# A change to a kernel

A Trainium2 kernel in Tile. Each change is traced through the code before it is run; then its result is given, and at the end why.

## The inputs

From the reference program:

~~~python
D_MODEL = 1024
BATCH = 1
SEQ = 512
DEPTH = 1
PLE_DIM = 256
MIX_WIDTH = D_MODEL
ATTN_WIDTH = MIX_WIDTH // 2
CONV_WIDTH = MIX_WIDTH - ATTN_WIDTH
V_DIM = 64
NOPE_DIM = 64
ROPE_DIM = 32
N_ATTN_HEADS = ATTN_WIDTH // V_DIM
Q_RANK = D_MODEL // 4
KV_RANK = D_MODEL // 4
N_CONV_GROUPS = 8
CONV_K = 3
IN_COLS = Q_RANK + KV_RANK + ROPE_DIM + 3 * CONV_WIDTH
D_FF = ((8 * D_MODEL // 3 + 255) // 256) * 256
ROPE_THETA = 10000.0
Q_BLOCK = 128
EPS = 1e-6
DEPTH_2 = 2
CHUNK = 64
N_MIXERS = 2
RET_HEADS = 4
RET_DK = D_MODEL // RET_HEADS
RET_DV = 2 * RET_DK
RET_QK = RET_HEADS * RET_DK
RET_VW = RET_HEADS * RET_DV
ROPE_BASE = 10000.0
ATT_HEADS = 16
ATT_DH = D_MODEL // ATT_HEADS
PAST_CHUNKS = 8
BAND_PAST = PAST_CHUNKS * CHUNK
BAND = (PAST_CHUNKS + 1) * CHUNK
MAX_REL = 256
REL_TABLE = MAX_REL + CHUNK
D_FF_2 = 4 * D_MODEL
_drawn_inputs = setup_inputs
def setup_inputs(seed=0):
    out = dict(first_inputs(seed))
    for name, value in second_inputs(seed + 1).items():
        if name != "x":
            out[name + "_2"] = value
    return out
def setup_inputs(seed=0):
    import zlib
    import numpy as np
    out = dict(_drawn_inputs(seed))
    spreads = {}
    factors = {'ple_norm': 3.065,
     'mix_norm_g_2': 4.024,
     'ret_gn_g_2': 8.0,
     'att_rel_bias_2': 8.0,
     'mlp_norm_g_2': 3.259}
    for name, (base, spread) in spreads.items():
        noise = np.random.default_rng([zlib.crc32(name.encode()), seed]).standard_normal(out[name].shape)
        drawn = base * np.exp(spread * noise) if base else spread * noise
        out[name] = __import__('jax').numpy.asarray(drawn.astype(out[name].dtype))
    for name, factor in factors.items():
        out[name] = (out[name] * factor).astype(out[name].dtype)
    return out
~~~

## The kernel

This version passes the check below.

~~~python
from contextlib import ExitStack
import concourse.bass as bass
import concourse.tile as tile
from concourse import mybir
from concourse._compat import with_exitstack
F32 = mybir.dt.float32
F32R = mybir.dt.float32r
I32 = mybir.dt.int32
AF = mybir.ActivationFunctionType
ALU = mybir.AluOpType
AX = mybir.AxisListType
P = 128
T = 512
NT = T // P
D = 1024
KT = D // P
EPS = 1e-6
HW = 80
N_E = (18, 8)
W_OUT = (5, 1, 4, 10, 12)
DOWN = (12, 1, 3, 10, 12)
HC = 200
HE = 60
WARM = 12
CONV = (0, 10, 10, 10, 10, 10, 10)
PER = (12, 14, 12, 14, 12, 13, 12, 12, 12)
OUT = (5, 3)
LAT = (6,6,12,6,8,5,2)
HID = (5, 5)
N_RET = (10, 8)
N_MLP = ((10, 8), (10, 8))
N_CH = (16, 8)
GG = (9, 7, 6)
FIN = (9, 7)
CO = (1, 6)
PER2 = (10,) * 16 + (4,)
HR = 1
BIG = 1.0e30
MAGIC = 12582912.0
INV2PI = (0.15911865234375, 3.628432750701904e-05, 6.4192136051133275e-09, 1.4246381851990009e-12)
GAINS = [
    ("mix_pre", 8), ("q_norm", 2), ("kv_norm", 2), ("conv_w", 12), ("attn_gn", 4), ("conv_gn", 4),
    ("mix_post", 8), ("ffn_pre", 8), ("ffn_post", 8), ("ple", 8), ("mix0", 8), ("mix1", 8),
    ("ret_gn", 16), ("mlp0", 8), ("mlp1", 8), ("final", 8),
]
GOFF = {}
_n = 0
for _name, _cnt in GAINS:
    GOFF[_name] = _n
    _n += _cnt
NGAIN = _n
@with_exitstack
def kernel_body(
    ctx: ExitStack,
    tc: tile.TileContext,
    xT, pT, pos, gains, ident_c, trig_c, causal_c, rope_c, decay_c, strips,
    w_lat, w_in, w_uqk, w_uv, w_oa, w_oc, w_gu, w_gate, w_up, w_down, w_ple_proj, w_pg, w_ple_gate,
    r_qkg, r_v, r_out, a_qk, a_v, a_out, m_w1, m_w2,
    outT,
):
    nc = tc.nc
    act, dve, pe, sp = nc.scalar, nc.vector, nc.tensor, nc.sync
    const = ctx.enter_context(tc.tile_pool(name="const", bufs=1))
    wpool = ctx.enter_context(tc.tile_pool(name="wpool", bufs=3))
    ppool = ctx.enter_context(tc.tile_pool(name="ppool", bufs=22))
    tpool = ctx.enter_context(tc.tile_pool(name="tpool", bufs=8))
    spool = ctx.enter_context(tc.tile_pool(name="spool", bufs=2))
    dpool = ctx.enter_context(tc.tile_pool(name="dpool", bufs=1, space=bass.MemoryType.DRAM))
    psum = ctx.enter_context(tc.tile_pool(name="psum", bufs=8, space=bass.MemoryType.PSUM))
    ctx.enter_context(tc.manual_schedule(engines={mybir.EngineType.PE}))
    def pair():
        return ppool.tile([P, 2, T], F32R, tag="p", name="pair")
    def tmp(dt=F32):
        return tpool.tile([P, T], dt, tag="t", name="tmp")
    def bank(n=T):
        return psum.tile([P, n], F32, tag="b", name="bank")
    def small(n=NT, dt=F32, tag="sm"):
        return spool.tile([P, n], dt, tag=tag, name="small", bufs=12)
    def f32(ap):
        return ap.bitcast(F32)
    def g_(name, i):
        c = GOFF[name] + i
        return gn[:, c:c + 1]
    def mul(out, a, b):
        dve.tensor_tensor(out=out, in0=a, in1=b, op=ALU.mult)
    def add(out, a, b):
        dve.tensor_tensor(out=out, in0=a, in1=b, op=ALU.add)
    def sub(out, a, b):
        dve.tensor_tensor(out=out, in0=a, in1=b, op=ALU.subtract)
    def copy(out, a):
        act.activation(out, a, AF.Copy)
    def split(dst, src, rows=slice(0, P)):
        copy(dst[rows, 0, :], src[rows, :])
        sub(dst[rows, 1, :], src[rows, :], f32(dst[rows, 0, :]))
    def split_gain(src, gain, dst=None, tok=slice(0, T)):
        dst = pair() if dst is None else dst
        act.activation(dst[:, 0, tok], src[:, tok], AF.Copy, scale=gain)
        dve.scalar_tensor_tensor(out=dst[:, 1, tok], in0=src[:, tok], scalar=gain, in1=f32(dst[:, 0, tok]),
                                 op0=ALU.mult, op1=ALU.subtract)
        return dst
    def apply_norm(dst, src, gain, r):
        dve.scalar_tensor_tensor(out=dst, in0=src, scalar=gain, in1=r, op0=ALU.mult, op1=ALU.mult)
    def weight_tiles(pool=None):
        raw = wpool.tile([P, 8 * P], F32, tag="wr", name="wr")
        return [raw] + [(pool or wpool).tile([P, 8 * P], F32R, tag=t, name=t) for t in ("wh", "wl")]
    def load_weights(t, src, c):
        raw, hi, lo = t
        sp.dma_start(raw[:, c], src[:, c])
        with tc.high_priority(offset=HW):
            copy(hi[:, c], raw[:, c])
            nc.gpsimd.tensor_tensor(out=lo[:, c], in0=raw[:, c], in1=f32(hi[:, c]), op=ALU.subtract)
    def weights(src, n=8 * P):
        t = weight_tiles()
        load_weights(t, src, slice(0, n))
        return t[1:]
    def rows(src, mt, k0=0, nk=8):
        return src[mt * P:(mt + 1) * P, k0 * P:(k0 + nk) * P]
    def mm3(out, ah, al, bh, bl, start, stop):
        pe.matmul(out, lhsT=ah, rhs=bh, start=start, stop=False)
        pe.matmul(out, lhsT=al, rhs=bh, start=False, stop=False)
        pe.matmul(out, lhsT=ah, rhs=bl, start=False, stop=stop)
    ALL = slice(0, T)
    HALVES = (slice(0, T // 2), slice(T // 2, T))
    def units(out, w, cols, acts, start=True, stop=True, tok=ALL):
        hi, lo = w
        n = len(acts)
        for i, (c, a) in enumerate(zip(cols, acts)):
            mm3(out[:, tok], hi[:, c:c + P], lo[:, c:c + P], a[:, 0, tok], a[:, 1, tok],
                start and i == 0, stop and i == n - 1)
            if i < n - 1:
                yield
    def load4(src, n, acts=None, prepare=None, start=0, pool=None):
        out = []
        for kk in range(start, start + n):
            w = weight_tiles(pool)
            for k in range(2):
                load_weights(w, src[kk * P:(kk + 1) * P, :], slice(k * T, (k + 1) * T))
                if prepare is not None:
                    acts.append(prepare(2 * kk + k))
            out.append(w[1:])
        return out
    def units4(outs, src, acts, prepare=None, loaded=None, tok=ALL, pool=None):
        loaded = [] if loaded is None else loaded
        for kk in range(KT // 2):
            if kk == len(loaded):
                loaded += load4(src, 1, acts, prepare, kk, pool if kk < 3 else None)
            w = loaded[kk]
            for k in range(2):
                a = acts[2 * kk + k]
                for m in range(4):
                    c = slice(k * T + m * P, k * T + (m + 1) * P)
                    mm3(outs[m][:, tok], w[0][:, c], w[1][:, c], a[:, 0, tok], a[:, 1, tok],
                        kk + k == 0, kk == KT // 2 - 1 and k == 1)
                    yield
    def units_tok(outs, src, r0, acts):
        nk = len(acts)
        for kk in range(nk // 2):
            w = weights(src[(r0 + kk) * P:(r0 + kk + 1) * P, :])
            for t in range(NT):
                ts = slice(t * P, (t + 1) * P)
                for k in range(2):
                    a = acts[2 * kk + k]
                    c = slice(k * T, (k + 1) * T)
                    mm3(outs[t], a[:, 0, ts], a[:, 1, ts], w[0][:, c], w[1][:, c],
                        kk + k == 0, 2 * kk + k == nk - 1)
                    if 2 * kk + k < nk - 1 or t < NT - 1:
                        yield
    def pull(gen, n):
        for _ in range(n):
            next(gen, None)
    def drain(gen):
        for _ in gen:
            pass
    K8 = [k * P for k in range(KT)]
    class Norm:
        def __init__(self, n, t0=0, nt=NT, acc=None):
            self.n, self.nt = n, nt
            self.tok = slice(t0 * P, (t0 + nt) * P)
            self.acc, self.r, self.col = acc, None, None
            self.waiting = []
        def square(self, src):
            w = self.nt * P
            if self.acc is None:
                self.acc = tmp()[:, :w]
                act.activation(self.acc, src, AF.Square)
            else:
                t = tmp()[:, :w]
                act.activation(t, src, AF.Square)
                add(self.acc, self.acc, t)
        def column(self):
            ps = bank()
            for t in range(self.nt):
                ts = slice(t * P, (t + 1) * P)
                pe.transpose(ps[:, ts], self.acc[:, ts], ident)
            with tc.high_priority(offset=HC):
                self.root(ps)
        def root(self, ps):
            a, na, u, h, y, w = (small(dt=d, tag=g)[:, :self.nt] for d, g in ((F32, "sm"),) * 4 + ((I32, "smi"), (F32, "sm")))
            dve.tensor_reduce(out=a, in_=ps.rearrange("p (t f) -> p t f", f=P)[:, :self.nt, :], op=ALU.add, axis=AX.X)
            dve.tensor_scalar(a, a, 1.0 / self.n, EPS, ALU.mult, ALU.add)
            dve.tensor_scalar(y, a.bitcast(I32), -0.5, 1595932665.0, ALU.mult, ALU.add)
            dve.tensor_scalar(na, a, -0.703952253, None, ALU.mult)
            y = y.bitcast(F32)
            mul(u, y, y)
            mul(u, u, na)
            dve.scalar_tensor_tensor(out=y, in0=u, scalar=0.703952253 * 2.38924456, in1=y, op0=ALU.add, op1=ALU.mult)
            mul(u, y, y)
            mul(h, u, a)
            dve.tensor_scalar(w, y, 0.375, None, ALU.mult)
            dve.scalar_tensor_tensor(out=h, in0=h, scalar=-10.0 / 3.0, in1=h, op0=ALU.add, op1=ALU.mult)
            dve.scalar_tensor_tensor(out=w, in0=h, scalar=5.0, in1=w, op0=ALU.add, op1=ALU.mult)
            self.col = w
        def spread(self, sbuf=True):
            ps = bank()[:, :self.nt * P]
            for t in range(self.nt):
                pe.transpose(ps[:, t * P:(t + 1) * P], self.col[:, t:t + 1].to_broadcast([P, P]), ident)
            self.r = ps
            if sbuf:
                self.r = spool.tile([P, T], F32, tag="rb", name="rb", bufs=3)
                with tc.high_priority(offset=HC):
                    copy(self.r, ps)
            for f in self.waiting:
                f()
        def then(self, f):
            if self.r is None:
                self.waiting.append(f)
            else:
                f()
        def run(self, gen, a=10, b=8):
            pull(gen, a)
            self.column()
            pull(gen, b)
            self.spread()
    class SplitNorm:
        def __init__(self, n):
            self.whole = Norm(n)
        def square(self, src):
            self.whole.square(src)
        def fold(self):
            acc = self.whole.acc
            self.halves = [Norm(self.whole.n, t, 2, acc[:, t * P:(t + 2) * P]) for t in (0, 2)]
    class Head:
        def __init__(self, qp, kp, rws, strip, scale, vps, c, done, on_act=False, stacked=0):
            self.on_act, self.stacked = on_act, stacked
            self.qp, self.kp, self.rws, self.strip, self.scale = qp, kp, rws, strip, scale
            self.vps, self.c, self.done = vps, c, done
            self.mx, self.sm, self.rs = small(), small(), small()
            self.s = {}
            self.pt = None
        def scores(self, i):
            n = (i + 1) * P
            qs = slice(i * P, n)
            ps = bank()
            qp, kp, rws, col = self.qp, self.kp, self.rws, slice(i, i + 1)
            if self.stacked:
                e = self.stacked - 1
                pe.matmul(ps[:, :n], lhsT=qp[:, e, qs], rhs=kp[0][:, e, :n], start=True, stop=False)
                pe.matmul(ps[:, :n], lhsT=qp[rws, e, qs], rhs=kp[1][rws, :n], start=False, stop=True)
            else:
                mm3(ps[:, :n], qp[rws, 0, qs], qp[rws, 1, qs], kp[rws, 0, :n], kp[rws, 1, :n], True, True)
            s = self.s[i] = tmp()
            dve.tensor_tensor_reduce(out=s[:, :n], in0=ps[:, :n], in1=self.strip[:, T - n:T], scale=-self.scale,
                                     scalar=3.0e38, op0=ALU.add, op1=ALU.min, accum_out=self.mx[:, col])
            act.activation(s[:, :n], s[:, :n], AF.Exp, bias=self.mx[:, col], scale=-1.0,
                           accum_out=self.sm[:, col])
            dve.reciprocal(self.rs[:, col], self.sm[:, col])
            if self.on_act:
                act.activation(s[:, :n], s[:, :n], AF.Copy, scale=self.rs[:, col])
            else:
                dve.tensor_scalar(s[:, :n], s[:, :n], self.rs[:, col], None, ALU.mult)
        def turn(self, i, ptp):
            if self.pt is None:
                self.pt = [ptp.tile([P, NT, T], F32R, tag=f"pt{e}", name="pt") for e in range(2)]
            pt, s = bank(), self.s.pop(i)
            for j in range(i + 1):
                pe.transpose(pt[:, j * P:(j + 1) * P], s[:, j * P:(j + 1) * P], ident)
            ptv = pt.rearrange("p (j n) -> p j n", j=NT)[:, :i + 1, :]
            dh, dl = (t[:, :i + 1, i * P:(i + 1) * P] for t in self.pt)
            copy(dh, ptv)
            sub(dl, ptv, f32(dh))
        def pv(self):
            po = bank()
            for j in range(NT):
                v = self.vps[j][:, self.c:self.c + P]
                both = (po[:, j * P:], v, self.pt[0][:, j, j * P:])
                one = (po[:64, j * P:], v[:, :64], self.pt[1][:, j, j * P:])
                for o, a, b in (both, one) if j < NT - 1 else (one, both):
                    pe.matmul(o, lhsT=a, rhs=b, start=j == 0 and a is v, stop=j == NT - 1 and a is v)
            self.done(po)
    def join(dst, po):
        t = tmp()
        copy(t[:64, :], po[64:, :])
        add(dst, po[:64, :], t[:64, :])
    def value_tile(pool, ps, col=None):
        if pool is None:
            v = pair().rearrange("p e t -> p (e t)")
        else:
            v = pool.tile([P, 2 * T], F32R, tag="v", name="v", bufs=4)
        v4 = v.rearrange("p (h e d) -> p h e d", e=2, d=64)
        s3 = ps.rearrange("p (h d) -> p h d", d=64)
        if col is None:
            copy(v4[:, :, 0, :], s3)
            sub(v4[:, :, 1, :], s3, f32(v4[:, :, 0, :]))
        else:
            act.activation(v4[:, :, 0, :], s3, AF.Copy, scale=col)
            dve.scalar_tensor_tensor(out=v4[:, :, 1, :], in0=s3, scalar=col, in1=f32(v4[:, :, 0, :]),
                                     op0=ALU.mult, op1=ALU.subtract)
        return v
    def attention(n, head, fill, per, ptp, last):
        prev = None
        for h in range(n + 1):
            cur = head(h) if h < n else None
            if cur:
                cur.scores(3)
                pull(fill, 2)
                cur.scores(2)
            else:
                pull(fill, last)
            if prev:
                prev.pv()
            if cur:
                pull(fill, 1)
                cur.scores(1)
                cur.scores(0)
                pull(fill, per(h) - 5)
                cur.turn(3, ptp)
                pull(fill, 1)
                cur.turn(2, ptp)
                pull(fill, 1)
                cur.turn(1, ptp)
                cur.turn(0, ptp)
            prev = cur
    gn = const.tile([P, NGAIN], F32, name="gn", tag="gn")
    xs = []
    for kt in range(KT):
        t = const.tile([P, T], F32, name=f"x{kt}", tag=f"x{kt}")
        xs.append(t)
    warm = tmp().bitcast(mybir.dt.bfloat16)[:, :T]
    dve.memset(warm, 0.0)
    copy(small(1), warm[:, 0:1])
    ident = const.tile([P, P], F32, name="ident", tag="ident")
    pp, es, n_e, es_t = [], [], Norm(D), []
    def embed_load():
        for k in range(2):
            pr = pair()
            raw = tmp()
            act.dma_start(raw, pT[k * P:(k + 1) * P, :])
            split(pr, raw)
            pp.append(pr)
    def embed(n):
        for mt in range(len(es), len(es) + n):
            if mt % 2 == 0:
                w = weights(w_ple_proj[(mt // 4) * P:(mt // 4 + 1) * P, mt % 4 * 2 * P:(mt % 4 + 2) * 2 * P], 4 * P)
            ps = bank()
            yield from units(ps, w, K8[:2] if mt % 2 == 0 else K8[2:4], pp)
            y = f32(es_t[mt // 2][:, mt % 2, :])
            with tc.high_priority(offset=HE):
                copy(y, ps)
            es.append(y)
            if mt >= 6:
                n_e.square(y)
            yield
    ys, ys_t, mixed = [], [], []
    n_post = SplitNorm(D)
    with tc.tile_pool(name="m1", bufs=1) as m1, tc.tile_pool(name="pt1", bufs=1) as ptp:
        tcst = m1.tile([P, 1], F32, name="tcst", tag="tcst")
        posi = m1.tile([P, 64], I32, name="posi", tag="posi")
        causal = m1.tile([P, T], F32, name="causal", tag="causal")
        n_x = Norm(D)
        hn = []
        nc.gpsimd.dma_start(gn, gains)
        act.dma_start(xs[0], xT[:P, :])
        def first_in(kt):
            if kt > 0:
                sp.dma_start(xs[kt], xT[kt * P:(kt + 1) * P, :])
            if kt == 3:
                sp.dma_start(tcst, trig_c)
                sp.dma_start(posi, pos)
                sp.dma_start(ident, ident_c)
            if kt == KT - 1:
                sp.dma_start(causal, causal_c)
            return split_gain(xs[kt], g_("mix_pre", kt))
        ps = bank()
        for _ in range(WARM):
            pe.matmul(ps, lhsT=warm[:, 0:P], rhs=warm, start=True, stop=True)
        lat_ps = [bank() for _ in range(4)]
        drain(units4(lat_ps, w_lat, hn, first_in))
        for kt in range(KT):
            n_x.square(xs[kt])
        trig = m1.tile([P, T], F32, name="trig", tag="trig")
        def angles():
            posf, ang, k_, fr, acc, al = (m1.tile([P, 64], F32, name=f"a{i}", tag=f"a{i}") for i in range(6))
            ah = m1.tile([P, 64], F32R, name="ah", tag="ah")
            sc = m1.tile([P, 3, 64], F32, name="sc", tag="sc")
            dve.tensor_copy(posf, posi)
            dve.tensor_scalar(ang, posf, tcst[:, 0:1], None, ALU.mult)
            dve.tensor_copy(ah, ang)
            sub(al, ang, f32(ah))
            first = True
            for a, ns in ((f32(ah), 4), (al, 3)):
                for c in INV2PI[:ns]:
                    dve.tensor_scalar(k_, a, c, MAGIC, ALU.mult, ALU.add)
                    dve.tensor_scalar(k_, k_, MAGIC, None, ALU.subtract)
                    t = acc if first else fr
                    dve.scalar_tensor_tensor(out=t, in0=a, scalar=c, in1=k_, op0=ALU.mult, op1=ALU.subtract)
                    if not first:
                        add(acc, acc, fr)
                    first = False
            for i, off in enumerate((0.25, 0.5, 0.0)):
                dve.tensor_scalar(fr, acc, off, None, ALU.add)
                dve.tensor_scalar(k_, fr, MAGIC, None, ALU.add)
                dve.tensor_scalar(k_, k_, MAGIC, None, ALU.subtract)
                sub(sc[:, i, :], fr, k_)
            act.activation(sc, sc, AF.Sin, scale=6.2831850)
            hbm = dpool.tile([8, 16, 3, 64], F32, name="hbm", tag="hbm")
            nc.gpsimd.dma_start(hbm.rearrange("b f i n -> (b f) i n"), sc)
            for q, i in enumerate((0, 0, 1, 2) * 2):
                r0 = 16 * q
                nc.gpsimd.dma_start(trig[r0:r0 + 16, :].rearrange("f (b n) -> f b n", b=8),
                                    hbm[:, :, i, :].rearrange("b f n -> f b n"))
        angles()
        keys = [[pair(), pair()] for _ in range(2)]
        krs, conv, late, vps = [], [], [], []
        n_conv = Norm(512)
        def rotated_keys(i):
            for e, rw in enumerate((slice(64, 128), slice(0, 64))):
                split(keys[i][e], krs[0], rw)
        def first_fill():
            w = weights(rows(w_in, 0))
            ps = bank()
            yield from units(ps, w, K8, hn)
            def key_rope(ps=ps):
                z, z2 = tmp(), tmp()
                kr = m1.tile([P, T], F32, name="kr", tag="kr")
                mul(z, ps, n_x.r)
                mul(z, z, trig)
                copy(z2[0:32, :], z[32:64, :])
                add(kr[0:32, :], z[0:32, :], z2[0:32, :])
                for r0 in (32, 64, 96):
                    copy(kr[r0:r0 + 32, :], kr[0:32, :])
                krs.append(kr)
                rotated_keys(0)
            late.append(key_rope)
            yield
            for c in range(4):
                zz = []
                for part in (1, 2, 0):
                    w = weights(rows(w_in, 1 + 4 * part + c))
                    ps = bank()
                    yield from units(ps, w, K8, hn)
                    def gate(ps=ps, part=part, c=c, zz=zz):
                        if part == 1:
                            zz.append(tmp())
                            copy(zz[0], ps)
                        elif part == 2:
                            u = zz[0]
                            mul(u, ps, u)
                            mul(u, u, r_sq)
                            y = m1.tile([P, T], F32, name=f"conv{c}", tag=f"conv{c}")
                            conv.append(y)
                            dve.tensor_scalar(y, u, g_("conv_w", c), None, ALU.mult)
                            for k in (1, 2):
                                dve.scalar_tensor_tensor(out=y[:, k:], in0=u[:, :T - k],
                                                         scalar=g_("conv_w", 4 * k + c), in1=y[:, k:],
                                                         op0=ALU.mult, op1=ALU.add)
                        else:
                            y = conv[c]
                            mul(y, ps, y)
                            mul(y, y, n_x.r)
                            n_conv.square(y)
                    if vps:
                        gate()
                    else:
                        late.append(gate)
                    yield
        fill = first_fill()
        lat = {}
        n_lat = [Norm(256), Norm(256)]
        zs = []
        def latents():
            for m in range(4):
                z = tmp()
                mul(z, lat_ps[m], n_x.r)
                n_lat[m // 2].square(z)
                zs.append(z)
        n_x.then(latents)
        n_x.run(fill, *LAT[:2])
        pull(fill, LAT[2])
        n_lat[0].column()
        n_lat[1].column()
        pull(fill, LAT[3])
        for i in (1, 0):
            n_lat[i].spread()
            nm = ("q_norm", "kv_norm")[i]
            lat[nm] = []
            for j in range(2):
                t = tmp()
                apply_norm(t, zs[2 * i + j], g_(nm, j), n_lat[i].r)
                pr = pair()
                split(pr, t)
                lat[nm].append(pr)
        r_sq = m1.tile([P, T], F32, name="r_sq", tag="r_sq")
        mul(r_sq, n_x.r, n_x.r)
        late.pop(0)()
        pull(fill, LAT[4])
        att = [m1.tile([P, T], F32, name=f"att{i}", tag=f"att{i}") for i in range(4)]
        wq = [None]
        qs = {}
        n_att = Norm(512)
        def project(h):
            if h == 2:
                rotated_keys(1)
            if h % 2 == 0:
                wq[0] = weights(w_uqk[(h // 2) * P:(h // 2 + 1) * P, :], 6 * P)
                ps = bank()
                yield from units(ps, wq[0], K8[:2], lat["kv_norm"])
                for e in range(2):
                    rw = slice(64 * e, 64 * e + 64)
                    k = keys[h // 2 % 2][e]
                    copy(k[rw, 0, :], ps[rw, :])
                    sub(k[rw, 1, :], ps[rw, :], f32(k[rw, 0, :]))
                yield
            ps = bank()
            yield from units(ps, wq[0], K8[2:4] if h % 2 == 0 else K8[4:6], lat["q_norm"])
            raw = tmp()
            nope, turned = (slice(0, 64), slice(64, 128))[::1 if h % 2 == 0 else -1]
            copy(raw[nope, :], ps[nope, :])
            mul(raw[turned, :], ps[turned, :], trig[turned, :])
            qs[h] = pair()
            split(qs[h], raw)
            yield
        def conv_out():
            for mt in range(KT):
                if mt % 2 == 0:
                    w = weights(rows(w_oc, mt // 2))
                    ys_t.append(pair())
                ps = bank()
                yield from units(ps, w, K8[mt % 2 * 4:mt % 2 * 4 + 4], mixed)
                ys.append(f32(ys_t[-1][:, mt % 2, :]))
                n_conv.then(lambda y=ys[-1], ps=ps: mul(y, ps, n_conv.r))
                yield
        def mixer_fill():
            for h in range(1, 7):
                yield from project(h)
                if h == 6:
                    embed_load()
                for _ in range(CONV[h]):
                    next(fill, None)
                    yield
            yield from fill
            es_t.append(pair())
            for c in range(4):
                mixed.append(split_gain(conv[c], g_("conv_gn", c)))
            yield from embed(2)
            yield from project(7)
            co = conv_out()
            for _ in range(CO[0]):
                next(co)
                yield
            n_conv.column()
            for _ in range(CO[1]):
                next(co)
                yield
            n_conv.spread()
            yield from co
        def mla_head(h):
            def done(po):
                join(att[h // 2][64 * (h % 2):64 * (h % 2) + 64, :], po)
                if h % 2:
                    n_att.square(att[h // 2])
            return Head(qs.pop(h), keys[h // 2 % 2][h % 2], slice(0, P), causal, 96 ** -0.5, vps, h * P, done, True)
        first = project(0)
        pull(first, 2)
        banks = [bank() for _ in range(NT)]
        values = units_tok(banks, w_uv, 0, lat["kv_norm"])
        pull(values, LAT[6])
        drain(first)
        drain(values)
        vps += [value_tile(None, ps) for ps in banks]
        for f in late:
            f()
        pull(fill, LAT[5])
        mf = mixer_fill()
        attention(8, mla_head, mf, lambda h: PER[h], ptp, PER[8])
        pull(mf, OUT[0])
        n_att.column()
        drain(mf)
        heads = []
        for i in range(4):
            heads.append(split_gain(att[i], g_("attn_gn", i)))
        def out_unit(mt, ps, w, tok):
            yield from units(ps, w, K8[mt % 2 * 4:mt % 2 * 4 + 4], heads, tok=tok)
            def evacuate():
                y, t = ys[mt][:, tok], tmp()[:, tok]
                mul(t, ps[:, tok], n_att.r[:, tok])
                add(y, y, t)
                (n_post if tok == ALL else n_post.halves[HALVES.index(tok)]).square(y)
            n_att.then(evacuate)
            yield
        def att_out():
            for mt in range(5):
                if mt % 2 == 0:
                    w = weights(rows(w_oa, mt // 2))
                yield from out_unit(mt, bank(), w, ALL)
            ws = [w] + [weights(rows(w_oa, 3))] * 2
            ps3 = [bank() for _ in ws]
            n_post.fold()
            for tok in HALVES:
                for k in range(3):
                    yield from out_unit(5 + k, ps3[k], ws[k], tok)
        out = att_out()
        pull(out, OUT[1])
        n_att.spread()
        pull(out, 32 + W_OUT[0] - OUT[1])
        n_post.halves[0].column()
        drain(out)
    ff = tc.tile_pool(name="ff", bufs=3, reuse_waits="tile")
    ffp = ff.__enter__()
    def post_norm_add(norm, ys, gname, nxt):
        tok = norm.tok
        for mt in range(KT):
            t = tmp()
            apply_norm(t[:, tok], ys[mt][:, tok], g_(gname, mt), norm.r)
            add(xs[mt][:, tok], xs[mt][:, tok], t[:, tok])
            nxt(mt, tok)
    def boundary(norm, ys, gname, nxt, fill, counts, src, acts, loaded):
        a, b = norm.halves
        pull(fill, counts[1])
        a.spread(False)
        post_norm_add(a, ys, gname, nxt)
        pull(fill, counts[2])
        banks = [bank() for _ in range(4)]
        first = units4(banks, src, acts, loaded=loaded, tok=a.tok, pool=ffp)
        pull(first, counts[3])
        b.column()
        pull(first, counts[4])
        b.spread(False)
        post_norm_add(b, ys, gname, nxt)
        drain(first)
        drain(fill)
        return banks, units4(banks, src, acts, loaded=loaded, tok=b.tok)
    es_t += [pair(), pair()]
    hn = [pair() for _ in range(KT)]
    def ffn_in(mt, tok):
        split_gain(xs[mt], g_("ffn_pre", mt), hn[mt], tok)
    w4 = load4(w_gu, 1, pool=ffp)
    banks, rest = boundary(n_post, ys, "mix_post", ffn_in, embed(4), W_OUT, w_gu, hn, w4)
    n_x = Norm(D)
    for mt in range(KT):
        n_x.square(xs[mt])
    drain(rest)
    accs = []
    n_post = SplitNorm(D)
    for y in es:
        n_e.square(y)
    def hidden(hid, pg, pu):
        tg, tu = tmp(), tmp()
        mul(tg, pg, n_x.r)
        act.activation(tg, tg, AF.Silu)
        mul(tu, pu, n_x.r)
        mul(tu, tu, tg)
        pr = pair()
        split(pr, tu)
        hid.append(pr)
    def hidden_group(hid, tiles):
        for i in tiles:
            ps = []
            for src in (w_gate, w_up):
                w = weights(rows(src, i))
                ps.append(bank())
                yield from units(ps[-1], w, K8, hn)
                if src is w_up:
                    n_x.then(lambda ps=ps: hidden(hid, *ps))
                yield
    h0 = 0
    for nh in (8, 8, 6):
        hid = []
        if h0 == 0:
            for i in range(2):
                n_x.then(lambda i=i: hidden(hid, banks[i], banks[2 + i]))
            gen = hidden_group(hid, range(2, nh))
            n_x.run(gen, *HID)
            drain(gen)
        else:
            drain(hidden_group(hid, range(h0, h0 + nh)))
        last = h0 + nh == 22
        for mt in range(KT - 3 if last else KT):
            w = weights(rows(w_down, mt, h0, nh), nh * P)
            ps = bank()
            drain(units(ps, w, K8[:nh], hid))
            if h0 == 0:
                y = ffp.tile([P, T], F32, name=f"f{mt}", tag=f"f{mt}", bufs=1)
                copy(y, ps)
                accs.append(y)
            else:
                add(accs[mt], accs[mt], ps)
            if last:
                n_post.square(accs[mt])
        if last:
            ws = [weights(rows(w_down, mt, h0, nh), nh * P) for mt in range(KT - 3, KT)]
            ps3 = [bank() for _ in ws]
            n_post.fold()
            def down_last(norm):
                tok = norm.tok
                for mt in range(KT - 3, KT):
                    w, ps = ws[mt - KT + 3], ps3[mt - KT + 3]
                    yield from units(ps, w, K8[:nh], hid, tok=tok)
                    add(accs[mt][:, tok], accs[mt][:, tok], ps[:, tok])
                    norm.square(accs[mt][:, tok])
                    yield
            drain(down_last(n_post.halves[0]))
            second = down_last(n_post.halves[1])
            pull(second, DOWN[0])
            n_post.halves[0].column()
            drain(second)
        h0 += nh
    es_t.append(pair())
    hx = [pair() for _ in range(KT)]
    def ple_in(mt, tok):
        copy(hx[mt][:, 0, tok], xs[mt][:, tok])
        sub(hx[mt][:, 1, tok], xs[mt][:, tok], f32(hx[mt][:, 0, tok]))
    w4 = load4(w_pg, 1, pool=ffp)
    banks, rest = boundary(n_post, accs, "ffn_post", ple_in, embed(2), DOWN, w_pg, hx, w4)
    def embed_add(ps, mt):
        t = tmp()
        act.activation(t, ps, AF.Sigmoid)
        mul(t, t, es[mt])
        add(xs[mt], xs[mt], t)
    class Next:
        def __init__(self, gname):
            self.gname, self.norm, self.hn = gname, Norm(D), [None] * KT
        def take(self, mt):
            self.hn[mt] = split_gain(xs[mt], g_(self.gname, mt))
            self.norm.square(xs[mt])
    nx = Next("mix0")
    n_e.run(rest, *N_E)
    for mt in range(KT):
        apply_norm(es[mt], es[mt], g_("ple", mt), n_e.r)
    drain(rest)
    for mt in range(KT):
        if mt >= 4:
            w = weights(rows(w_ple_gate, mt - 4))
            banks.append(bank())
            drain(units(banks[mt], w, K8, hx))
        embed_add(banks[mt], mt)
        if mt > 0:
            nx.take(mt - 1)
    nx.take(KT - 1)
    ff.__exit__(None, None, None)
    def mlp(i, now, nxt):
        norm, hn = now.norm, now.hn
        def square_relu(hid, ps):
            t = tmp()
            mul(t, ps, norm.r)
            dve.scalar_tensor_tensor(out=t, in0=t, scalar=0.0, in1=t, op0=ALU.max, op1=ALU.mult)
            pr = pair()
            split(pr, t)
            hid.append(pr)
        def group(hid, grp):
            for j in range(8):
                w = weights(rows(m_w1, i * 32 + grp * 8 + j))
                ps = bank()
                yield from units(ps, w, K8, hn)
                norm.then(lambda ps=ps: square_relu(hid, ps))
                yield
        for grp in range(4):
            hid = []
            gen = group(hid, grp)
            if grp == 0:
                norm.run(gen, *N_MLP[i])
            drain(gen)
            ends = grp == 3 and nxt is None
            for mt in range(KT - 3 if ends else KT):
                w = weights(rows(m_w2, i * KT + mt, grp * 8))
                ps = bank()
                drain(units(ps, w, K8, hid))
                add(xs[mt], xs[mt], ps)
                if ends:
                    final.square(xs[mt])
                elif grp == 3:
                    nxt.take(mt)
            if ends:
                finish(hid, [weights(rows(m_w2, i * KT + mt, grp * 8)) for mt in range(KT - 3, KT)])
    final = SplitNorm(D)
    def finish(hid, ws):
        ps3 = [bank() for _ in ws]
        def product(norm):
            tok = norm.tok
            for w, ps, x in zip(ws, ps3, xs[KT - 3:]):
                yield from units(ps, w, K8, hid, tok=tok)
                add(x[:, tok], x[:, tok], ps[:, tok])
                norm.square(x[:, tok])
                yield
        def output(norm, out):
            tok = norm.tok
            norm.spread(False)
            if norm is b:
                r = tmp()[:, tok]
                copy(r, norm.r)
            for mt in range(KT):
                o = out[mt // 2][:, mt % 2, tok]
                if norm is a:
                    apply_norm(o, xs[mt][:, tok], g_("final", mt), norm.r)
                elif mt % 4 == 3:
                    nc.gpsimd.tensor_tensor(out=o, in0=o, in1=r, op=ALU.mult)
                else:
                    mul(o, o, norm.r)
                (sp, act)[mt % 2].dma_start(outT[mt * P:(mt + 1) * P, tok], o)
        final.fold()
        a, b = final.halves
        drain(product(a))
        second = product(b)
        pull(second, FIN[0])
        a.column()
        pull(second, FIN[1])
        out = [f32(pair()) for _ in range(KT // 2)]
        output(a, out)
        drain(second)
        b.column()
        for mt in range(KT):
            act.activation(out[mt // 2][:, mt % 2, b.tok], xs[mt][:, b.tok], AF.Copy, scale=g_("final", mt))
        output(b, out)
    with tc.tile_pool(name="m2", bufs=1, reuse_waits="tile") as m2:
        cs = []
        for i in range(2):
            t = m2.tile([P, T], F32, name=f"rc{i}", tag=f"rc{i}")
            act.dma_start(t, rope_c[i * P:(i + 1) * P, :])
            cs.append(t)
        norm, hn = nx.norm, nx.hn
        norm.then(lambda: [mul(t, t, norm.r) for t in cs])
        qks, decs = {}, {}
        def query_key(h):
            decs[h] = m2.tile([P, T], F32, name="dec", tag="dec", bufs=2)
            act.dma_start(decs[h], decay_c[h * P:(h + 1) * P, :])
            qks[h] = []
            for base in (0, 8):
                ps = []
                def turn(ps=ps):
                    t1, t2, t3 = tmp(), tmp(), tmp()
                    mul(t1, ps[0], cs[0])
                    mul(t2, ps[1], cs[1])
                    sub(t1, t1, t2)
                    mul(t2, ps[0], cs[1])
                    mul(t3, ps[1], cs[0])
                    add(t2, t2, t3)
                    for t in (t1, t2):
                        pr = pair()
                        split(pr, t)
                        qks[h].append(pr)
                for e in range(2):
                    w = weights(rows(r_qkg, base + 2 * h + e))
                    ps.append(bank())
                    yield from units(ps[e], w, K8, hn)
                    if e:
                        norm.then(turn)
                    yield
        def values(h):
            banks = [bank() for _ in range(NT)]
            drain(units_tok(banks, r_v, 4 * h, hn))
            vps = []
            for t in range(NT):
                v, s = tmp(), small(1, tag="s1")
                act.activation(v, banks[t], AF.Copy, scale=norm.col[:, t:t + 1], accum_out=s)
                dve.tensor_scalar(s, s, -1.0 / T, None, ALU.mult)
                pr = m2.tile([P, 2, T], F32R, tag="rv", name="rv", bufs=8)
                act.activation(pr[:, 0, :], v, AF.Identity, bias=s)
                dve.scalar_tensor_tensor(out=pr[:, 1, :], in0=v, scalar=s, in1=f32(pr[:, 0, :]),
                                         op0=ALU.add, op1=ALU.subtract)
                vps.append(pr)
            return vps
        def retain(h):
            qk = qks.pop(h)
            pts = []
            for j in range(NT):
                n = T - j * P
                ps = bank()
                ms = slice(j * P, (j + 1) * P)
                for k in range(2):
                    qp, kp = qk[k], qk[2 + k]
                    mm3(ps[:, :n], kp[:, 0, ms], kp[:, 1, ms], qp[:, 0, j * P:], qp[:, 1, j * P:],
                        k == 0, k == 1)
                t = tmp()
                mul(t[:, :n], ps[:, :n], decs[h][:, :n])
                pr = m2.tile([P, 2, T], F32R, tag="rv", name="rv", bufs=8)
                copy(pr[:, 0, :n], t[:, :n])
                sub(pr[:, 1, :n], t[:, :n], f32(pr[:, 0, :n]))
                pts.append(pr)
            return pts
        def outputs(vps, pts, gnorm):
            os_ = []
            for e in range(4):
                po = bank()
                es_ = slice(e * P, (e + 1) * P)
                for j in range(NT):
                    n = T - j * P
                    mm3(po[:, j * P:], vps[j][:, 0, es_], vps[j][:, 1, es_], pts[j][:, 0, :n],
                        pts[j][:, 1, :n], j == 0, j == NT - 1)
                if e % 2 == 0:
                    ot = pair()
                o = f32(ot[:, e % 2, :])
                copy(o, po)
                gnorm.square(po)
                os_.append(o)
            return os_
        def gates(h, gnorm, os_, ys):
            for e in range(4):
                w = weights(rows(r_qkg, 16 + 4 * h + e))
                ps = bank()
                yield from units(ps, w, K8, hn)
                t = tmp()
                mul(t, ps, norm.r)
                act.activation(t, t, AF.Silu)
                def finish(t=t, e=e):
                    mul(t, t, gnorm.r)
                    dve.scalar_tensor_tensor(out=t, in0=os_[e], scalar=g_("ret_gn", 4 * h + e), in1=t,
                                             op0=ALU.mult, op1=ALU.mult)
                    pr = pair()
                    split(pr, t)
                    ys.append(pr)
                gnorm.then(finish)
                yield
        nx = Next("mlp0")
        gen = query_key(0)
        norm.run(gen, *N_RET)
        drain(gen)
        for h in range(4):
            if h % 2 == 0:
                ys = []
            vps = values(h)
            pts = retain(h)
            gnorm, os_ = Norm(T), []
            gg = gates(h, gnorm, os_, ys)
            pull(gg, GG[0])
            os_ += outputs(vps, pts, gnorm)
            pull(gg, GG[1])
            gnorm.column()
            pull(gg, GG[2])
            gnorm.spread()
            drain(gg)
            if h < 3:
                drain(query_key(h + 1))
            if h % 2:
                for mt in range(KT):
                    w = weights(rows(r_out, mt, 4 * (h - 1)))
                    ps = bank()
                    drain(units(ps, w, K8, ys))
                    add(xs[mt], xs[mt], ps)
                    if h == 3:
                        nx.take(mt)
    now, nx = nx, Next("mix1")
    mlp(0, now, nx)
    with tc.tile_pool(name="m3", bufs=2, reuse_waits="tile") as m3, tc.tile_pool(name="pt3", bufs=1) as ptp:
        norm, hn = nx.norm, nx.hn
        outs, vv, qks = {}, {}, {}
        def values8(c):
            banks = [bank() for _ in range(NT)]
            yield from units_tok(banks, a_v, 4 * c, hn)
            norm.then(lambda: vv.update({c: [value_tile(m3, banks[t], norm.col[:, t:t + 1])
                                             for t in range(NT)]}))
            yield
        def project2(hp):
            qk = []
            for base, sc in ((0, 0.125), (8, 1.0)):
                w = weights(rows(a_qk, base + hp))
                ps = bank()
                yield from units(ps, w, K8, hn)
                t = tmp()
                dve.scalar_tensor_tensor(out=t, in0=ps, scalar=sc, in1=norm.r, op0=ALU.mult, op1=ALU.mult)
                pr = pair()
                for e in range(2):
                    here, there = (slice(0, 64), slice(64, 128))[::1 if e == 0 else -1]
                    copy(pr[here, e, :], t[here, :])
                    if base == 0:
                        sub(pr[there, e, :], t[here, :], f32(pr[here, e, :]))
                    else:
                        copy(pr[there, e, :], t[here, :])
                qk.append(pr)
                if base == 0:
                    yield
            kl = m3.tile([P, T], F32R, name="kl", tag="kl", bufs=3)
            for e in range(2):
                rw = slice(64 * e, 64 * e + 64)
                sub(kl[rw, :], t[rw, :], f32(pr[rw, e, :]))
            qks[hp] = qk[0], (qk[1], kl)
            yield
        nx = Next("mlp1")
        def output(pairs, final):
            for mt in range(KT):
                w = weights(rows(a_out, mt, pairs[0], len(pairs)), len(pairs) * P)
                ps = bank()
                yield from units(ps, w, K8, [outs[p] for p in pairs])
                add(xs[mt], xs[mt], ps)
                if final:
                    nx.take(mt)
                yield
        def chunk_fill():
            for hp in (2, 3, 4):
                yield from project2(hp)
            yield from values8(1)
            for hp in (5, 6, 7):
                yield from project2(hp)
            yield from output(range(5), False)
        otmp = {}
        def chunk_head(h):
            hp, e = h // 2, h % 2
            strip = m3.tile([P, T], F32, name="strip", tag="strip")
            act.dma_start(strip, strips[h * P:(h + 1) * P, :])
            rw = slice(64 * e, 64 * e + 64)
            def done(po):
                if e == 0:
                    otmp[hp] = tmp()
                join(otmp[hp][rw, :], po)
                if e == 1:
                    outs[hp] = pair()
                    split(outs[hp], otmp.pop(hp))
            return Head(*qks[hp], rw, strip, 1.0, vv[h // 8], (h % 8) * P, done, False, e + 1)
        gen = values8(0)
        norm.run(gen, *N_CH)
        drain(gen)
        for hp in range(2):
            drain(project2(hp))
        cf = chunk_fill()
        attention(16, chunk_head, cf, lambda h: PER2[h], ptp, PER2[16])
        drain(cf)
        drain(output(range(5, 8), True))
    mlp(1, nx, None)
_INS = ["xT", "pT", "pos", "gains", "ident_c", "trig_c", "causal_c", "rope_c", "decay_c", "strips",
        "w_lat", "w_in", "w_uqk", "w_uv", "w_oa", "w_oc", "w_gu", "w_gate", "w_up", "w_down", "w_ple_proj",
        "w_pg", "w_ple_gate",
        "r_qkg", "r_v", "r_out", "a_qk", "a_v", "a_out", "m_w1", "m_w2"]
def _constants():
    import numpy as np
    f32 = np.float32
    half = 16
    inv = (1.0 / np.power(f32(10000.0), np.arange(half, dtype=f32) / f32(half))).astype(f32)
    trig = np.tile(inv, 8).reshape(128, 1)
    p = np.arange(128)[:, None]
    u = np.arange(512)[None, :]
    causal = np.where(u - 384 > p, f32(-BIG), f32(0.0)).astype(f32)
    inv2 = np.exp(-np.log(f32(10000.0)) * np.arange(128, dtype=f32) / f32(128)).astype(f32)
    ang = (np.arange(512, dtype=f32)[None, :] * inv2[:, None]).astype(f32)
    rope = np.concatenate([np.cos(ang), np.sin(ang)], 0).astype(f32)
    dec = []
    for h in range(4):
        lg = np.log1p(-np.exp2(-5.0 - h))
        d = np.exp(lg * np.abs(u - p)) / 16.0
        d = np.where((u // 64) >= (p // 64), d, 0.0)
        dec.append(d)
    decay = np.concatenate(dec, 0).astype(f32)
    return np.eye(128, dtype=f32), trig, causal, rope, decay
def _layout(i):
    import numpy as np
    def tiles(w):
        k, m = w.shape
        return w.reshape(k // 128, 128, m // 128, 128).transpose(2, 1, 0, 3).reshape(m, k)
    def vtiles(w):
        k, m = w.shape
        return w.reshape(k // 256, 2, 128, m // 512, 512).transpose(3, 0, 2, 1, 4).reshape(-1, 1024)
    def halves(w):
        return w.reshape(4, 128, 4, 2, 128).transpose(2, 1, 3, 0, 4).reshape(-1, 1024)
    def pieces(w):
        m = w.shape[1]
        return w.reshape(2, 128, m // 512, 4, 128).transpose(2, 1, 3, 0, 4).reshape(-1, 1024)
    a = {}
    a["xT"] = i["x"][0].T
    a["pT"] = i["p"][0, 0].T
    a["pos"] = np.repeat(i["positions"].reshape(8, 1, 64), 16, 1).reshape(128, 64)
    cols = [i["mix_pre_norm"], i["q_norm"], i["kv_norm"], i["conv_w"], i["attn_group_norm"],
            i["conv_group_norm"], i["mix_post_norm"], i["ffn_pre_norm"], i["ffn_post_norm"], i["ple_norm"],
            i["mix_norm_g_2"], i["ret_gn_g_2"], i["mlp_norm_g_2"], i["final_norm_g_2"]]
    a["gains"] = np.concatenate([c.reshape(-1, 128) for c in cols], 0).T
    a["ident_c"], a["trig_c"], a["causal_c"], a["rope_c"], a["decay_c"] = _constants()
    rb = i["att_rel_bias_2"][0]
    p = np.arange(128)[:, None]
    u = np.arange(512)[None, :]
    rel = u - 384 - p
    seen = (p >= 64) | (u < 448)
    idx = np.minimum(np.maximum(rel, -256) + 256, 319)
    a["strips"] = np.where(seen[None], rb[:, idx], np.float32(-BIG)).reshape(16 * 128, 512)
    w = i["w_in"][0]
    rp = w[:, 512:544]
    rs = np.concatenate([rp[:, 16:], rp[:, :16]], 1)
    a["w_lat"] = vtiles(w[:, :512])
    a["w_in"] = tiles(np.concatenate([rp, rs, rp, rs, w[:, 544:]], 1))
    w = i["w_uq"][0].reshape(256, 8, 96)
    wt = np.concatenate([w[:, :, 64:], w[:, :, 80:], w[:, :, 64:80]], 2)
    wq = np.concatenate([w[:, 0::2, :64], wt[:, 0::2], wt[:, 1::2], w[:, 1::2, :64]], 2)
    wq = wq.reshape(2, 128, 4, 2, 128)
    w = i["w_ukv"][0].reshape(256, 8, 128)
    wk = w[:, :, :64].reshape(2, 128, 4, 1, 128)
    a["w_uqk"] = np.concatenate([wk, wq], 3).transpose(2, 1, 3, 0, 4).reshape(4 * 128, 768)
    a["w_uv"] = vtiles(w[:, :, 64:].reshape(256, 512))
    w = i["w_out"][0]
    a["w_oa"], a["w_oc"] = halves(w[:512]), halves(w[512:])
    wg, wu = i["w_gate"][0], i["w_up"][0]
    a["w_gu"] = vtiles(np.concatenate([wg[:, :256], wu[:, :256]], 1))
    a["w_gate"] = tiles(wg)
    a["w_up"] = tiles(wu)
    a["w_down"] = tiles(i["w_down"][0])
    a["w_ple_proj"] = pieces(i["w_ple_proj"][0])
    w = i["w_ple_gate"][0]
    a["w_pg"] = vtiles(w[:, :512])
    a["w_ple_gate"] = tiles(w[:, 512:])
    w = i["ret_w_in_2"][0]
    a["r_qkg"] = tiles(np.concatenate([w[:, :2048], w[:, 4096:]], 1))
    a["r_v"] = vtiles(w[:, 2048:4096])
    a["r_out"] = tiles(i["ret_w_out_2"][0])
    w = i["att_w_in_2"][0]
    a["a_qk"] = tiles(w[:, :2048])
    a["a_v"] = vtiles(w[:, 2048:])
    a["a_out"] = tiles(i["att_w_out_2"][0])
    a["m_w1"] = np.concatenate([tiles(m) for m in i["mlp_w1_2"]], 0)
    a["m_w2"] = np.concatenate([tiles(m) for m in i["mlp_w2_2"]], 0)
    return a
def kernel(**inputs):
    import numpy as _np
    import concourse.bacc as _bacc
    import concourse.tile as _tile
    from concourse import mybir as _mybir
    from concourse.bass_utils import run_bass_kernel_spmd as _run
    laid = _layout({k: _np.asarray(v) for k, v in inputs.items()})
    nc = _bacc.Bacc("TRN2", target_bir_lowering=False, num_devices=1)
    arrays, args = {}, []
    for name in _INS:
        a = _np.ascontiguousarray(laid[name])
        arrays[f"in_{name}_dram"] = a
        args.append(nc.dram_tensor(f"in_{name}_dram", a.shape, _mybir.dt.from_np(a.dtype), kind="ExternalInput").ap())
    args.append(nc.dram_tensor("out_0_dram", (1024, 512), F32, kind="ExternalOutput").ap())
    with _tile.TileContext(nc) as tc:
        kernel_body(tc, *args)
    r = _run(nc, [arrays], core_ids=[0])
    got = r.results[0]["out_0_dram"]
    return _np.ascontiguousarray(got.T).reshape(1, 512, 1024)
~~~

## The check

Each version is built for the chip and then run in the instruction-level simulator with its race detector on. The run must end, and the outputs must be finite and agree with the reference within bounds. A version can fail by a data race, a semaphore race, a deadlock, NaN or inf, wrong values, a read of memory that it has not written, or a refusal by the build. The simulator fills memory that was never written with NaN and refuses most reads of bytes that still belong to an earlier tile. Tile gives a tile its slot at its first write; tiles of one tag take their slots in the order in which the code first writes them, while other ready work may be reordered; a deadlock over slots is found when the kernel is built.

## Change 1, to the kernel above

~~~diff
--- before.py
+++ after.py
@@ -21,11 +21,10 @@
 DOWN = (12, 1, 3, 10, 12)
 HC = 200
 HE = 60
-WARM = 12
 CONV = (0, 10, 10, 10, 10, 10, 10)
 PER = (12, 14, 12, 14, 12, 13, 12, 12, 12)
 OUT = (5, 3)
-LAT = (6,6,12,6,8,5,2)
+LAT = (6,6,12,6,11,5,6)
 HID = (5, 5)
 N_RET = (10, 8)
 N_MLP = ((10, 8), (10, 8))
@@ -335,9 +334,9 @@
     for kt in range(KT):
         t = const.tile([P, T], F32, name=f"x{kt}", tag=f"x{kt}")
         xs.append(t)
-    warm = tmp().bitcast(mybir.dt.bfloat16)[:, :T]
+    warm = small(1)
     dve.memset(warm, 0.0)
-    copy(small(1), warm[:, 0:1])
+    copy(warm, warm)
     ident = const.tile([P, P], F32, name="ident", tag="ident")
     pp, es, n_e, es_t = [], [], Norm(D), []
     def embed_load():
@@ -380,9 +379,6 @@
             if kt == KT - 1:
                 sp.dma_start(causal, causal_c)
             return split_gain(xs[kt], g_("mix_pre", kt))
-        ps = bank()
-        for _ in range(WARM):
-            pe.matmul(ps, lhsT=warm[:, 0:P], rhs=warm, start=True, stop=True)
         lat_ps = [bank() for _ in range(4)]
         drain(units4(lat_ps, w_lat, hn, first_in))
         for kt in range(KT):
@@ -795,17 +791,20 @@
             tok = norm.tok
             norm.spread(False)
             if norm is b:
-                r = tmp()[:, tok]
+                rows_, r = norm.r, tmp()[:, tok]
+                norm.spread(False)
                 copy(r, norm.r)
             for mt in range(KT):
                 o = out[mt // 2][:, mt % 2, tok]
                 if norm is a:
                     apply_norm(o, xs[mt][:, tok], g_("final", mt), norm.r)
-                elif mt % 4 == 3:
+                elif mt in (5, 7):
                     nc.gpsimd.tensor_tensor(out=o, in0=o, in1=r, op=ALU.mult)
                 else:
-                    mul(o, o, norm.r)
-                (sp, act)[mt % 2].dma_start(outT[mt * P:(mt + 1) * P, tok], o)
+                    mul(o, o, rows_)
+                if mt % 2:
+                    dst = outT[(mt - 1) * P:(mt + 1) * P, tok].rearrange("(e p) t -> p e t", e=2)
+                    (sp, act)[mt // 2 % 2].dma_start(dst, out[mt // 2][:, :, tok])
         final.fold()
         a, b = final.halves
         drain(product(a))
~~~

### Trace

**1. The hunks, in order.**
- Hunk 1 deletes `WARM`. It changes `LAT[4]` from 8 to 11 (advances of `fill`) and `LAT[6]` from 2 to 6 (advances of `values`). Both decide how many PSUM tiles of tag "b" (8 slots) are open at once.
- Hunk 2 makes `warm` a [128,1] F32 tile of tag "sm" in place of a tag "t" tile, and copies it onto itself.
- Hunk 3 drops the warm-up bank and its matmuls.
- Hunk 4 touches `output` in `finish`. For the second half it spreads twice (two banks), multiplies from `rows_` on DVE and from `r` on GpSimd for tiles 5 and 7, and stores two row blocks per DMA.

**2. Warm tile.** `dve.memset(warm, 0.0)` writes all of [128,1] before `copy(warm, warm)` reads it. The copy is the same size in place, and Tile orders the pair. The matmuls that read the old `warm` are gone, and no other line names `warm` or `WARM`. The removed bank had no reader, so nothing needs its data. Nothing fails here.

**3. Where `fill` stands after `LAT[4]`.** In `units` with 8 activations there are 7 yields inside, and `first_fill` yields once more after each unit, so a unit takes 8 advances. The advances are 6 + 6 in `n_x.run`, then 12 (24), then 6 (30), then `pull(fill, LAT[4])`.

- Old: 30 + 8 = 38. Advances 1–8 are the key rope, 9–16 c=0 part 1, 17–24 c=0 part 2, 25–32 c=0 part 0. Advances 33–38 are six products of c=1 part 1.
- New: 30 + 11 = 41. Advance 40 finishes c=1 part 1. Advance 41 enters c=1 part 2, calls `bank()` and issues its first `mm3`, so that bank takes its slot.

`vps` is empty at this point, so `late.append(gate)` runs rather than `gate()`. The key-rope bank has its reader in `late.pop(0)()`, which comes before this pull, so it can be freed. The open banks are therefore c0p1, c0p2, c0p0, c1p1 and c1p2: five. The old version had four.

**4. Other banks at that moment.** `lat_ps` is read by `latents`, run from `n_x.spread()`. The `column` banks are read by `root`, and the `spread` banks are copied to SBUF (`sbuf=True`). All of those readers precede this point in the code and depend on nothing later. Five stays the count.

**5. `pull(first, 2)`.** `project(0)` opens a bank for the keys, and its second advance issues the last `mm3` and the copies into `keys[0]`. Those key tiles were already first written by `rotated_keys(0)`, so the copies need no new slot and the bank frees. Five remain.

**6. `pull(values, LAT[6])`.** `units_tok` has nk = 2, so kk = 0 only, with t = 0..3 and k = 0,1. It yields after each `mm3` except the last. Six advances cover t0, t1 and t2 completely, so three banks take slots: v0, v1, v2. The total is 5 + 3 = 8, the whole pool (`bufs=8`). The old two advances gave v0 only, for 4 + 1 = 5.

**7. `drain(first)`.** The next PE product is the query projection: `ps = bank()`, then `units(ps, wq[0], K8[2:4], lat["q_norm"])`. It needs a ninth slot. PE is under `tc.manual_schedule`, so its order is the code's order, and this matmul cannot be passed by later ones. Can one of the eight be freed first by work written later but ready now?

- v0, v1, v2: their readers are in `value_tile(None, ps)`, which first writes a `pair()` of tag "p". Earlier in the code `qs[h] = pair()` is first written by `split(qs[h], raw)`, and `raw` comes from the query `ps`. Tag "p" tiles are first written in code order, so the value tiles wait behind `qs[0]`, which waits for the ninth bank.
- c0p1 and c1p1: their gates run `zz.append(tmp())` and `copy(zz[0], ps)`, a first write of tag "t". The code first writes `raw = tmp()` of tag "t" earlier, in `project(0)`, through `copy(raw[nope, :], ps[nope, :])`. The gate's tile must follow `raw`, which waits for the ninth bank.
- c0p2: `mul(u, ps, u)` needs `zz[0]`, so it stands behind c0p1's gate.
- c0p0: `mul(y, ps, y)` needs `conv[0]`, which comes from c0p2's gate.
- c1p2: seven of its eight products come from later `fill` advances, behind the query projection on PE.

None of the eight can be released. The query matmul waits for a bank, every bank waits for a reader, and every reader waits for `raw`, `qs[0]` or a later PE product, all of which wait for the query matmul.

**8. Does the count hold against the old constants?** The old order held 4 late or open banks plus v0, and the query bank made six. That bank frees after the reads into `raw`, and then v1..v3 bring the total to 4 + 4 = 8, exactly the pool. The method gives a fit for the passing version and one too many for the new one. Advance 41 is what crosses the line: 40 would have held four banks, and 4 + 3 + 1 = 8.

**9. Would a smaller `LAT[6]` matter?** With 5 open banks the four value banks alone would need nine slots. With `LAT[6]` at 4 or less, however, the query bank would have been served by then, so `raw` would exist and the gates could run. The printed code has 6, so step 7 stands.

**10. The output hunk, briefly.** `b.column()` leaves `self.col` live, so both spreads read the same column. `waiting` is empty for `b`, so no callback repeats. The second bank feeds only `copy(r, norm.r)` and DVE reads `rows_` in the first, so ACT and DVE use different banks. GpSimd reads `o` and `r`, both SBUF, which suits the Trainium skill's PSUM page: GpSimd cannot touch PSUM. Each DVE product has one PSUM input. The store is issued at odd mt, after both halves of the pair are written, and its SBUF side keeps partitions in dim 0, with the block step on the DRAM side. No fault shows there.

**11. Weighing.** The output rewrite and the warm-up removal look sound. The slot cycle is certain, because PE order and the first-write order of tags "t" and "p" are all fixed by the code. It would be met when the kernel is built, before any value is computed. The forecast is a deadlock over the eight PSUM slots at the first head's query projection.

Verdict before the run: it deadlocks (chance of passing: 5 in 100).

### Result

The version deadlocked.

~~~text
DeadlockException: Deadlock detected!
Tile wr_1031 (needed by I-1034, InstDMACopy from kernel.py::107) is waiting for a slot of tag 'wr' (without tag= or offset=, a tile's tag is its name) of pool 'wpool' (bufs=3); all of that tag's slots are held by wr_844, wr_920, wr_989.
Tile wh_845 (needed by I-848, InstActivation from kernel.py::90) is waiting for a slot of tag 'wh' (without tag= or offset=, a tile's tag is its name) of pool 'wpool' (bufs=3); all of that tag's slots are held by wh_662, wh_676, wh_697.
Tile bank_720 (needed by I-721, InstMatmult from kernel.py::118) is waiting for a slot of tag 'b' of pool 'psum' (bufs=8); all of that tag's slots are held by bank_422, bank_478, bank_555, bank_636, bank_667, bank_692, bank_693, bank_694.
If the tiles on a line above must be live at the same time, raise bufs= for their tag or give some of them another tag.
  line 1128, in kernel: with _tile.TileContext(nc) as tc:
~~~

## Trying a fix

Steps 3, 6 and 7 found it: `bank_720` is the query bank; `bank_692` to `bank_694` are v0 to v2, and the other five holders are the late or open `fill` banks. The repair must leave one slot; stopping `fill` at advance 40 keeps `LAT[6]` = 6.

~~~diff
--- before.py
+++ after.py
@@ -25,5 +25,5 @@
 PER = (12, 14, 12, 14, 12, 13, 12, 12, 12)
 OUT = (5, 3)
-LAT = (6,6,12,6,11,5,6)
+LAT = (6,6,12,6,10,5,6)
 HID = (5, 5)
 N_RET = (10, 8)
~~~

At advance 40 the fill holds four banks; v0 to v2 and the query bank bring eight. The query bank frees once `raw` is written, so v3 makes eight again, and then the value tiles and late gates drain. The later fill stands two advances past the passing version, which shifts its tmp and pair writes slightly. The output hunk, hidden until now, adds one bank near the end, where few are open. Both risks look small. Chance of passing: 88 in 100.

The patched version passed the check.

The run confirms that `LAT[4]` = 10 beside `LAT[6]` = 6 clears the slot cycle for the check; it was not run on a chip. The patch cures the fault and gives up one of the three added `fill` advances. Another place to mend is `LAT[6]` = 4, which by count leaves room for the query bank; it was not run. The output hunk passed only together with the rest.

## Why change 1 failed

The rule is Tile's slot order: tiles of one tag take their slots in the order of their first writes in the code, and `tc.manual_schedule` fixes the order on PE as well. A PSUM bank that is held can therefore be freed for the query matmul only if neither its remaining products nor its readers wait on anything which that matmul feeds or which stands behind it on PE. Before the change, four open banks and one value bank left three slots, so the query bank was served first and released the rest. After it, five open banks and three value banks held all eight slots when the query matmul asked for one, and none of the eight met that condition.

On a chip. The build stops while the instructions are being ordered, so no program exists and nothing reaches a chip.

The trace in hindsight. Steps 3, 6 and 7 decided it, and they hold: the message shows eight holders and one bank waiting on a matmul. The patched version bears out step 8's case of 40 advances, where four open banks, three value banks and the query bank fill the pool exactly. It keeps the new warm tile and the output rewrite, so steps 2 and 10 are borne out in the simulator. Step 9's case is not run.

To carry over. When a constant that interleaves generators on a manually ordered PE changes, count, before each matmul that opens a bank, how many PSUM tiles of that bank's tag have begun and cannot be freed until that matmul has run, then add its own bank: the sum must not exceed the slots of that tag. A tile cannot be freed while one of its products or what its reader needs stands behind that matmul on PE, or while a reader's output tile is queued, within its tag, behind a tile that the matmul feeds.
